# A change to a kernel

A Trainium2 kernel in Tile. Each change is traced through the code before it is run; then its result is given, and at the end why.

## The inputs

From the reference program:

~~~python
D_MODEL = 1024
BATCH = 1
SEQ = 1024
DEPTH = 1
CHUNK = 64
LEFT_CHUNKS = 8
BAND = (LEFT_CHUNKS + 1) * CHUNK
ATT_HEADS = 8
ATT_HEAD_DIM = 64
ATT_WIDTH = ATT_HEADS * ATT_HEAD_DIM
MAX_REL = 128
LRU_WIDTH = D_MODEL
LRU_BLOCKS = 16
LRU_BLOCK = LRU_WIDTH // LRU_BLOCKS
CONV_WIDTH = 4
LRU_C = 8.0
D_FF = 2816
N_SUB = 3
EPS = 1e-6
PROJ_SIZES = (ATT_WIDTH, ATT_WIDTH, ATT_WIDTH, LRU_WIDTH, LRU_WIDTH, D_MODEL, D_MODEL)
PROJ_WIDTH = sum(PROJ_SIZES)
kernel_name = "hybrid_chunked_attn_rglru_macaron_block"
_drawn_inputs = setup_inputs
def setup_inputs(seed: int = 0) -> dict:
    key = jax.random.key(seed)
    ks = jax.random.split(key, 24)
    L, D, F, W = DEPTH, D_MODEL, D_FF, LRU_WIDTH
    nrm = lambda k, shape, fan_in: jax.random.normal(k, shape, jnp.float32) * (fan_in ** -0.5)
    u = jax.random.uniform(ks[20], (L, W), jnp.float32, 0.9, 0.999)
    p = u ** (1.0 / LRU_C)
    lam = jnp.log(p) - jnp.log1p(-p)
    return {
        "x": jax.random.normal(ks[0], (BATCH, SEQ, D), jnp.float32),
        "c": jax.random.normal(ks[1], (BATCH, D), jnp.float32),
        "w_ada": nrm(ks[2], (L, D, N_SUB * 3 * D), D) * 0.5,
        "b_ada": 0.02 * jax.random.normal(ks[3], (L, N_SUB * 3 * D), jnp.float32),
        "norm_pre": 1.0 + 0.05 * jax.random.normal(ks[4], (L, N_SUB, D), jnp.float32),
        "norm_post": 1.0 + 0.05 * jax.random.normal(ks[5], (L, N_SUB, D), jnp.float32),
        "ffn1_w_gu": nrm(ks[6], (L, D, 2 * F), D),
        "ffn1_w_down": nrm(ks[7], (L, F, D), F),
        "w_in": nrm(ks[8], (L, D, PROJ_WIDTH), D),
        "rel_bias": 0.5 * jax.random.normal(ks[9], (L, ATT_HEADS, 2 * MAX_REL + 1), jnp.float32),
        "conv_w": nrm(ks[10], (L, CONV_WIDTH, W), CONV_WIDTH),
        "conv_b": 0.02 * jax.random.normal(ks[11], (L, W), jnp.float32),
        "lru_wa": nrm(ks[12], (L, LRU_BLOCKS, LRU_BLOCK, LRU_BLOCK), LRU_BLOCK),
        "lru_ba": 0.02 * jax.random.normal(ks[13], (L, W), jnp.float32),
        "lru_wx": nrm(ks[14], (L, LRU_BLOCKS, LRU_BLOCK, LRU_BLOCK), LRU_BLOCK),
        "lru_bx": 0.02 * jax.random.normal(ks[15], (L, W), jnp.float32),
        "lru_lambda": lam,
        "w_att_o": nrm(ks[16], (L, ATT_WIDTH, D), ATT_WIDTH),
        "w_rec_o": nrm(ks[17], (L, W, D), W),
        "w_out": nrm(ks[18], (L, D, D), D),
        "ffn2_w_gu": nrm(ks[19], (L, D, 2 * F), D),
        "ffn2_w_down": nrm(ks[21], (L, F, D), F),
    }
def setup_inputs(seed=0):
    import zlib
    import numpy as np
    out = dict(_drawn_inputs(seed))
    spreads = {}
    factors = {'norm_post': 3.156, 'rel_bias': 3.193, 'conv_b': 3.043, 'lru_ba': 26.935, 'lru_bx': 8.0}
    for name, (base, spread) in spreads.items():
        noise = np.random.default_rng([zlib.crc32(name.encode()), seed]).standard_normal(out[name].shape)
        drawn = base * np.exp(spread * noise) if base else spread * noise
        out[name] = __import__('jax').numpy.asarray(drawn.astype(out[name].dtype))
    for name, factor in factors.items():
        out[name] = (out[name] * factor).astype(out[name].dtype)
    return out
~~~

## The kernel

This version passes the check below. Parts that the changes do not touch are left out, as marked.

~~~python
from contextlib import ExitStack
from functools import partial
from types import SimpleNamespace
import concourse.bass as bass
import concourse.tile as tile
from concourse import mybir
from concourse.masks import make_identity
from concourse._compat import with_exitstack
F32 = mybir.dt.float32
F32R = mybir.dt.float32r
BF16 = mybir.dt.bfloat16
AF = mybir.ActivationFunctionType
ALU = mybir.AluOpType
PE_ENGINE = mybir.EngineType.PE
CORE_ENGINES = {PE_ENGINE, mybir.EngineType.DVE, mybir.EngineType.Activation, mybir.EngineType.Pool}
ALL_ENGINES = {
    mybir.EngineType.PE, mybir.EngineType.DVE, mybir.EngineType.Activation, mybir.EngineType.Pool, mybir.EngineType.SP
}
PSUM = bass.MemoryType.PSUM
DRAM = bass.MemoryType.DRAM
P = 128
S = 1024
D = 1024
KB = D // P
SB = S // P
DFF = 2816
NF = DFF // P
HEADS = 8
HD = 64
AW = 512
EPS = 1e-6
# ... lines 32 to 44 stand in the diff
def kernel_body(
    ctx: ExitStack,
    tc: tile.TileContext,
    x, c, w_ada, b_ada, norm_pre, norm_post, ffn1_w_gu, ffn1_w_down, w_in, rel_rows,
    conv_w, conv_b, lru_wa, lru_ba, lru_wx, lru_bx, lru_lambda, w_att_o, w_rec_o,
    w_out, ffn2_w_gu, ffn2_w_down, out,
    upto: int = 3,
):
    nc = tc.nc
    x = x[0]
    out = out[0]
    w_ada = w_ada[0]
    w_in = w_in[0]
    cpool = ctx.enter_context(tc.tile_pool(name="cpool", bufs=1))
    hpool = ctx.enter_context(tc.tile_pool(name="hpool", bufs=16))
    wpool = ctx.enter_context(tc.tile_pool(name="wpool", bufs=4))
    pool = ctx.enter_context(tc.tile_pool(name="pool", bufs=1))
    dpool = ctx.enter_context(tc.tile_pool(name="dpool", bufs=1, space=DRAM))
    cnt = [0]
    tmp = [None]
    def nm(s):
        cnt[0] += 1
        return f"{s}_{cnt[0]}"
    def t4(name, dtype=F32, shape=(P, 1024)):
        return pool.tile(list(shape), dtype, tag="t4", bufs=22, name=nm(name))
    def tu(name, dtype=F32, shape=(P, 1024)):
        return tmp[0].tile(list(shape), dtype, tag="u", bufs=3, name=nm(name))
    def tv(name, shape=(P, 512)):
        return tmp[0].tile(list(shape), F32, tag="v", bufs=2, name=nm(name))
    def small(name, n=1):
        return cpool.tile([P, n], F32, tag=f"small{n}", bufs=12 if n == 1 else 2, name=nm(name))
    ident = cpool.tile([P, P], F32, name="ident")
    make_identity(nc, ident)
    ones_r = cpool.tile([P, P], F32R, name="ones_r")
    nc.vector.tensor_scalar(ones_r, ident, 0.0, 1.0, op0=ALU.mult, op1=ALU.add)
    ones = ones_r.bitcast(F32)
    nhalf = cpool.tile([P, 1], F32, name="nhalf")
    nc.vector.memset(nhalf, -0.5)
    ps = [None]
    nbank = [6]
    def bank(name):
        return ps[0].tile([P, 512], F32, tag="ps", bufs=nbank[0], name=nm(name))
    tr_home = ["tr"]
    def trbank(name):
        if tr_home[0] == "ps":
            return bank(name)
        return ps[0].tile([P, 512], F32, tag="tr", bufs=2, name=nm(name))
    colsA = cpool.tile([P, 104], F32, name="colsA")
    colsB = cpool.tile([P, 64], F32, name="colsB")
    def load_columns():
        rowsC = tu("rowsC", shape=(P, P))
        nc.sync.dma_start(rowsC[0:8, :], c.rearrange("o (k p) -> (o k) p", p=P))
        rowsA = tu("rowsA", shape=(P, P))
        nc.sync.dma_start(rowsA[0:72, :], b_ada.rearrange("o (k p) -> (o k) p", p=P))
        nc.sync.dma_start(rowsA[72:96, :], norm_pre.rearrange("o s (k p) -> (o s k) p", p=P))
        pa = trbank("pa")
        nc.tensor.transpose(pa[:, 0:8], rowsC[0:8, :], ident[0:8, 0:8])
        nc.scalar.activation(c_act, pa[:, 0:8], AF.Silu)
        nc.tensor.transpose(pa[:, 8:104], rowsA[0:96, :], ident[0:96, 0:96])
        nc.vector.tensor_copy(colsA[:, 8:104], pa[:, 8:104])
        nc.vector.tensor_scalar(colsA[:, 16:24], colsA[:, 16:24], 1.0, None, op0=ALU.add)
    def load_columns_b():
        rowsB = tu("rowsB", shape=(P, P))
        nc.scalar.dma_start(rowsB[0:32, :], conv_w.rearrange("o j (k p) -> (o j k) p", p=P))
        for i, v in enumerate((conv_b, lru_ba, lru_bx, lru_lambda)):
            nc.scalar.dma_start(rowsB[32 + 8 * i : 40 + 8 * i, :], v.rearrange("o (k p) -> (o k) p", p=P))
        yield
        yield
        yield
        pb = trbank("pb")
        nc.tensor.transpose(pb[:, 0:64], rowsB[0:64, :], ident[0:64, 0:64])
        nc.vector.tensor_copy(colsB, pb[:, 0:64])
        yield
    def split(raw, hi, lo, eng=None):
        nc.scalar.copy(hi, raw)
        (eng or nc.vector).tensor_tensor(lo, raw, hi.bitcast(F32), op=ALU.subtract)
    def prep(src, shape, eng=None, spare=False):
        raw = wpool.tile(shape, F32, tag="raw", bufs=3, name=nm("raw"))
        nc.sync.dma_start(raw, src)
        if spare:
            hi, lo = t4("wh", F32R, shape), t4("wl", F32R, shape)
        else:
            hi = wpool.tile(shape, F32R, tag="wh", bufs=4, name=nm("wh"))
            lo = wpool.tile(shape, F32R, tag="wl", bufs=4, name=nm("wl"))
# ... lines 129 to 152 left out
    BANK = "needs a bank"
    def ada_acc(v, alloc):
        acc = alloc("acc")
        for k in range(KB):
            if raw_home[0] == "t4":
                raw = t4("rawa")
            elif raw_home[0] == "u":
                raw = tu("rawa")
            else:
                raw = wpool.tile([P, 1024], F32, tag="raw", bufs=3, name=nm("rawa"))
# ... lines 163 to 172 left out
    def ada_cols(v):
        acc = None
        for acc in ada_acc(v, tu):
# ... lines 176 to 194 left out
    def ada_load(j):
        raws = []
        for half in range(2):
            raw = t4("rawa", shape=(P, 4, 2, P))
# ... lines 199 to 231 left out
    def ada_gate(sub, res_w, alloc=tu):
# ... lines 233 to 239 left out
        bb = tu("bb")
        nc.sync.dma_start(bb, brow(b_ada[0, v * D : (v + 1) * D]))
        for h in range(2):
            sl = slice(h * 512, (h + 1) * 512)
            ah, al = (tmp[0].tile([P, 512], F32R, tag="junk", bufs=2, name=nm("acch")) for _ in range(2))
# ... lines 245 to 250 left out
        bb2 = tu("bb2")
# ... lines 252 to 257 left out
    at = [None]
    def bg(n=1, banks=True):
        for _ in range(n):
            while bgq and (banks or at[0] is not BANK):
                try:
                    at[0] = next(bgq[0])
# ... lines 264 to 277 left out
    def new_h():
        hh = [hpool.tile([P, S], F32R, tag="h", bufs=16, name=nm("hh")) for _ in range(KB)]
        hl = [hpool.tile([P, S], F32R, tag="h", bufs=16, name=nm("hl")) for _ in range(KB)]
# ... lines 281 to 284 left out
    def evac_h(sub, sh, k, pt, hh, hl, on_act, with_lo=True, eng=None):
# ... lines 286 to 288 left out
        h32 = tv("h32")
# ... lines 290 to 302 left out
    class Epilogue:
# ... lines 304 to 307 left out
        def fetch(self, sb, alloc=tu):
# ... lines 309 to 342 left out
        def drain(self, n, **kw):
            for _ in range(min(n, len(self.ready))):
                half, k = self.ready.pop(0)
                self.make(half, [self.y[half * 4 + i] for i in range(4)], (k,), **kw)
        def finish(self, head, wait=HEAD_WAIT):
            for i, _ in enumerate(head):
                if i >= wait or (self.ready and self.ready[0][0] == 0):
                    self.drain(1)
                if i == 0:
                    self.update(SB - 3)
                    self.update(SB - 2)
                    self.norm(SB - 3)
                if i == 2:
                    self.update(SB - 1)
                    self.norm(SB - 2)
                if i == 5:
                    self.norm(SB - 1)
            self.drain(KB)
        def push_last(self, sb, y, pd):
# ... lines 362 to 366 left out
            junk = [tmp[0].tile([P, D], BF16, tag="junk", bufs=2, name=nm("junk")) for _ in range(2)]
# ... lines 368 to 380 left out
    def mm3(dst, w, kk, xhk, xlk, sh, first, last):
        sl = slice(sh * 512, (sh + 1) * 512)
        wh, wl = w
        nc.tensor.matmul(dst, wh[:, kk, :], xhk[:, sl], start=first, stop=False)
        nc.tensor.matmul(dst, wh[:, kk, :], xlk[:, sl], start=False, stop=False)
        nc.tensor.matmul(dst, wl[:, kk, :], xhk[:, sl], start=False, stop=last)
    def proj(w, xh, xl, shs=(0, 1), n=KB):
        dst = [bank("pj") for _ in shs]
# ... lines 389 to 392 left out
    ORDER = (1, 2, 6, 5, 7, 3, 4)
    def ffn(sub, w_gu, w_down, hh, hl, xin, xout):
# ... lines 395 to 398 left out
        direct = DIRECT[sub]
# ... lines 400 to 403 left out
        def gate_mul(fb, sh, pg, pu, alloc):
            a32 = alloc("a32", shape=(P, 512))
# ... lines 406 to 408 left out
        def load(fb, i):
            if fb >= NF or (fb, i) in wts or (fb, i) in raws:
                return
            spare = fb == 2 and sub == 0
            shape = [P, KB, P]
            if spare or fb > direct and i == 1:
                raw = t4("sr", F32, shape)
            elif fb == 1 and sub == 0:
                raw = tu("sr", F32, shape)
            else:
                raw = wpool.tile(shape, F32, tag="raw", bufs=3, name=nm("raw"))
            c0 = i * DFF + fb * P
            nc.sync.dma_start(raw, w_gu[:, c0 : c0 + P].rearrange("(k p) n -> p k n", p=P))
            raws[fb, i] = raw, spare
        def cut(fb, i):
            if (fb, i) not in raws:
                return
            raw, spare = raws.pop((fb, i))
            shape = [P, KB, P]
            if spare:
                hi, lo = t4("sh", F32R, shape), t4("sl", F32R, shape)
            else:
                hi = wpool.tile(shape, F32R, tag="wh", bufs=4, name=nm("wh"))
                lo = wpool.tile(shape, F32R, tag="wl", bufs=4, name=nm("wl"))
            split(raw, hi, lo, nc.gpsimd if fb < direct and sub == 0 or fb == 1 else nc.vector)
            wts[fb, i] = hi, lo
        def part(fb, sh, k):
            for i in range(2):
                if k == 0:
                    acc[fb, sh, i] = bank("pj")
                mm3(acc[fb, sh, i], wts[fb, i], k, hh[k], hl[k], sh, k == 0, k == KB - 1)
        def finish(fb, sh, alloc=None):
            gate_mul(fb, sh, acc.pop((fb, sh, 0)), acc.pop((fb, sh, 1)), alloc or tv)
        def fetch_raw():
            for i in range(2):
                load(0, i)
            load(1, 0)
        def fetch(n):
            for fb in range(n):
                for i in range(2):
                    load(fb, i)
                    cut(fb, i)
        hs, dif = {}, {}
        def sums():
            recon = {}
            def whole(kk):
                if kk < 4:
                    recon[kk] = top, bot = t4("top"), t4("bot")
                    for dst, k in ((top, kk), (bot, kk + 4)):
                        nc.gpsimd.tensor_tensor(dst, hh[k].bitcast(F32), hl[k].bitcast(F32), op=ALU.add)
            whole(0)
            yield
            for kk in range(4):
                top, bot = recon.pop(kk)
                w_, x_, y_, z_ = top[:, h1], top[:, h2], bot[:, h1], bot[:, h2]
                def high(i, s32):
                    hs[i, kk] = t4("hs", F32R, (P, 2, 512))
                    nc.scalar.copy(hs[i, kk][:, 0], s32)
                def low(i, s32):
                    t = hs[i, kk]
                    nc.vector.tensor_tensor(t[:, 1], s32, t[:, 0].bitcast(F32), op=ALU.subtract)
                s1, s2 = tv("hsum"), tv("hsum")
                nc.vector.tensor_tensor(s1, x_, w_, op=ALU.subtract)
                high(5, s1)
                whole(kk + 1)
                nc.vector.tensor_tensor(s2, z_, s1, op=ALU.subtract)
                high(6, s2)
                yield
                low(5, s1)
                nc.vector.tensor_tensor(y_, y_, s2, op=ALU.subtract)
                high(4, y_)
                yield
                low(6, s2)
                nc.vector.tensor_tensor(z_, z_, x_, op=ALU.subtract)
                yield
                low(4, y_)
                dif[kk] = z_
                yield
        def differences(kk):
            nc.scalar.copy(hh[kk][:, h2], dif[kk])
            nc.vector.tensor_tensor(hl[kk][:, h2], dif[kk], hh[kk][:, h2].bitcast(F32), op=ALU.subtract)
        summing = sums()
        def sum_step(n=1):
            for _ in range(n):
                next(summing, None)
        def moving(i, kk):
            if i in (4, 5, 6):
                t = hs[i, kk]
                return t[:, 0], t[:, 1]
            k, sl = {1: (kk, h1), 2: (kk + 4, h1), 3: (kk + 4, h2), 7: (kk, h2)}[i]
            return hh[k][:, sl], hl[k][:, sl]
        mixed, first_sum = {}, {}
        first_of = [None]
        def mix(fb, i):
            if fb >= NF:
                return
            g, u = raws[fb, 0][0], raws[fb, 1][0]
            a, b, c, e = g[:, :4], g[:, 4:], u[:, :4], u[:, 4:]
# ... lines 507 to 513 stand in the diff
            src = {1: a, 2: b, 6: a, 5: s1, 7: c, 3: b, 4: e}[i]
            if i == 6:
                pool(a, s1, a, ALU.subtract)
            tag = ("wh", "wl")[ORDER.index(i) % 2]
            t = wpool.tile([P, 2, 4, P], F32R, tag=tag, bufs=4, name=nm("wm"))
            nc.scalar.copy(t[:, 0], src)
            nc.vector.tensor_tensor(t[:, 1], src, t[:, 0].bitcast(F32), op=ALU.subtract)
            if i == 6:
                pool(b, b, a, ALU.subtract)
            mixed[fb, i] = t
        def product(fb, i, dst, first, last):
            t = mixed.pop((fb, i))
            for kk in range(4):
                xh, xl = moving(i, kk)
                nc.tensor.matmul(dst, t[:, 0, kk, :], xh, start=first and kk == 0, stop=False, skip_group_check=True)
                nc.tensor.matmul(dst, t[:, 0, kk, :], xl, start=False, stop=False, skip_group_check=True)
                nc.tensor.matmul(dst, t[:, 1, kk, :], xh, start=False, stop=last and kk == 3, skip_group_check=True)
        def block(fb, after):
            act, uv, pp = t4("act"), t4("mixes"), tu("pp", shape=(P, 512))
            low, upp, u, v = act[:, h1], act[:, h2], uv[:, h1], uv[:, h2]
            chain, b2 = bank("psX"), bank("psY")
            def vec(out, p, q, op=ALU.add):
                nc.vector.tensor_tensor(out, p, q, op=op)
            def run(i, dst, first):
                product(fb, i, dst, first, True)
            run(1, chain, True)
            nc.scalar.copy(u, chain)
            after(1)
            run(2, b2, True)
            vec(u, b2, u)
            nc.scalar.activation(low, u, AF.Silu)
            after(2)
            run(6, chain, False)
            nc.scalar.copy(v, chain)
            after(6)
            b3 = bank("psZ")
            run(5, b3, True)
            nc.scalar.copy(pp, b3)
            after(5)
            run(7, chain, False)
            vec(pp, chain, pp)
            after(7)
            run(3, b3, False)
            vec(v, b3, v)
            nc.scalar.activation(upp, v, AF.Silu)
            vec(upp, upp, pp, ALU.mult)
            after(3)
            run(4, chain, False)
            vec(low, low, chain, ALU.mult)
            after(4)
            nc.sync.dma_start(act_d[fb * P : (fb + 1) * P, :], act)
            if fb % 2 == 0:
                first_of[0] = act
            elif fb - 1 >= direct:
                kept[fb - 1, fb] = first_of[0], act
        def head():
            for fb in range(2):
                for k in range(KB):
# ... lines 572 to 613 stand in the diff
            load(direct + 1, 1)
            for fb in range(direct, NF):
                def after(i):
                    mix(fb + 1, i)
                    next(jobs, None)
                    if i == 3:
                        if next(early, BANK) is BANK and sub == 0:
                            raw_home[0] = "u"
                            bg(1)
                            raw_home[0] = "raw"
                    if fb == NF - 1 and i in ORDER[4:]:
                        units.fetch(ORDER[4:].index(i) + 1)
                ready[0] = fb
                block(fb, after)
                for i in range(2):
                    raws.pop((fb + 1, i), None)
                    load(fb + 2, i)
            ready[0] = NF
        PAIRS = NF // 2
        STREAM = (1, 2, 6, 5, 7, 3, 4)
        act_of = {1: (act_d, 0, 0), 2: (act_d, 1, 0), 4: (act_d, 1, 1), 6: (act_s, 0, 0),
                  7: (act_s, 0, 1), 3: (act_s, 1, 0), 5: (act_s, 1, 1)}
        down_of = {1: (w_down, 0, 0), 2: (w_down, 1, 0), 3: (w_down, 1, 1), 5: (down_s, 0, 0),
                   7: (down_s, 0, 1), 4: (down_s, 1, 0), 6: (down_s, 1, 1)}
        ready = [0]
        def rows(t, fb):
            return t[fb * P : (fb + 1) * P, :]
        kept = {}
        def pair_load(j, weights):
            if not weights and (2 * j, 2 * j + 1) in kept:
                return kept.pop((2 * j, 2 * j + 1))
            src = w_down if weights else act_d
            top, bot = t4("top"), t4("bot")
            nc.sync.dma_start(top, rows(src, 2 * j))
            nc.sync.dma_start(bot, rows(src, 2 * j + 1))
            return top, bot
        def pair_steps(j, weights, top, bot):
            t1, t2, b1, b2 = top[:, h1], top[:, h2], bot[:, h1], bot[:, h2]
            add, sub_ = ALU.add, ALU.subtract
            if weights:
                return (t1, t2, t1, sub_), (t2, b2, t2, sub_), (b2, b2, t1, sub_), (b1, b1, b2, sub_)
            return (b2, t2, b2, add), (t2, t1, t2, sub_), (t1, b2, t1, sub_), (b1, b1, t1, sub_)
        def all_sums():
            reload_ = [j for j in range(PAIRS) if 2 * j < direct]
            todo = [(j, True) for j in range(PAIRS)]
            for n, j in enumerate(reload_):
                todo.insert(2 * n + 2, (j, False))
            later = [j for j in range(PAIRS) if j not in reload_]
            n, loaded, ending = 0, [], []
            def step(hurry=False):
                nonlocal n
                n += 1
                while ending and (hurry or ending[0][0] + 2 <= n):
                    _, dst, j, tiles = ending.pop(0)
                    for k in range(2):
                        nc.scalar.dma_start(rows(dst, 2 * j + k), tiles[k])
                if todo and not loaded and not ending:
                    loaded.append((*todo[0], *pair_load(*todo.pop(0))))
            step()
            yield
            yield
            while todo or loaded or later:
                if later and ready[0] > 2 * later[0] + 1:
                    j = later.pop(0)
                    job = j, False, *pair_load(j, False)
                elif loaded:
                    job = loaded.pop()
                else:
                    step()
                    yield
                    continue
                for o, p, q, op in pair_steps(*job):
                    nc.gpsimd.tensor_tensor(o, p, q, op=op)
# ... lines 687 to 691 left out
        class Units:
# ... lines 693 to 699 left out
            def load(self, n):
                while self.loaded < min(n, len(self.order)):
                    p, j = self.order[self.loaded]
                    if self.loaded % 2 and p in STREAM[:4]:
                        raw = t4("rawd", F32, (P, 2, 512))
                    else:
                        raw = wpool.tile([P, 2, 512], F32, tag="raw", bufs=3, name=nm("rawd"))
                    for o, (t, k, half) in enumerate((act_of[p], down_of[p])):
                        nc.sync.dma_start(raw[:, o], rows(t, 2 * j + k)[:, (h1, h2)[half]])
                    self.raws[p, j] = raw
                    self.loaded += 1
            def fetch(self, n):
                self.load(n)
# ... lines 713 to 722 left out
            def take(self, p, j, ahead):
                n = self.order.index((p, j)) + 1
                self.load(n + ahead + (2 if p in STREAM[:3] else 0))
# ... lines 726 to 728 left out
        def down_phase(make, ahead):
# ... lines 730 to 740 left out
            yacc = {}
            def copy(sb, sl, src):
                if sb not in yacc:
                    yacc[sb] = t4("yacc")
                nc.scalar.copy(yacc[sb][:, sl], src)
            def add(sb, sl, src):
                nc.vector.tensor_tensor(yacc[sb][:, sl], yacc[sb][:, sl], src, op=ALU.add)
            reads = {
                1: ((copy, 0, h1),), 2: ((add, 0, h1),), 6: ((copy, 0, h2),),
                5: ((copy, half, h2), (add, 0, h2)), 7: ((add, half, h2),), 3: ((add, 0, h2),),
            }
            chain = [bank("px"), bank("px"), trbank("px"), trbank("px")]
            tr_home[0], raw_home[0] = "ps", "t4"
            for p in STREAM[:-1]:
                own = p in (1, 6, 7)
                dst = chain if own else [bank("pv") for _ in range(4)]
                for j in range(PAIRS):
                    ops = units.take(p, j, 3)
                    for i in range(half):
                        mm(dst[i], i, ops, j == 0 and p not in (6, 7), j == PAIRS - 1)
                    next(jobs, None)
                    bg(1, own)
                if p == 2:
                    for _ in jobs:
                        pass
                if p == 6:
                    bg_flush()
                    raw_home[0] = "raw"
                if p == 7:
                    for n in range(half):
                        epi.fetch(n, tu if n < 3 else t4)
                    epi.fetch(SB - 1, t4)
                for op, sb0, sl in reads[p]:
                    for i in range(half):
                        op(sb0 + i, sl, dst[i])
            p = STREAM[-1]
            for j in range(KEPT_FROM):
                ops = units.take(p, j, 3)
                for i in range(half):
                    mm(chain[i], i, ops, False, False)
                if j == 0:
                    units.fetch(len(units.order))
                puts, updates, norms = FIRST_HALF[j]
                for n in puts:
                    epi.put(n, yacc[n])
                for n in updates:
                    epi.update(n)
                for n in norms:
                    epi.norm(n)
            last_steps = {4: ((), (), 0), 5: ((4,), (), 3), 6: ((5,), (4,), 5), 7: ((6,), (5,), KB)}
            for i in range(half):
                sb = half + i
                for j in range(KEPT_FROM, PAIRS):
                    mm(chain[i], i, units.got[p, j], False, j == PAIRS - 1)
                if tail and i == half - 1:
                    epi.push_last(sb, yacc[sb], chain[i])
                    break
                copy(sb, h1, chain[i])
                epi.put(sb, yacc[sb])
                updates, norms, n_out = last_steps[sb]
                for n in updates:
                    epi.update(n)
                for n in norms:
                    epi.norm(n)
                if ahead:
                    ahead.fetch(i + 1)
                    epi.drain(n_out, on_act=(1, 1))
                epi.fetch(sb + 1)
            tr_home[0] = "tr"
            if ahead:
                epi.finish(ahead.head(), L_WAIT)
        def run(make, next_phase=None, started=0):
            with tc.manual_schedule(engines=CORE_ENGINES):
# ... lines 814 to 820 stand in the diff
    lru = {}
    def lru_constants():
        lam = colsB[:, 56:64]
        def col(n):
            return cpool.tile([P, KB], F32, name=f"sp_{n}")
        ax, ee, den, s_, s2, pl = (col(n) for n in ("ax", "ee", "den", "s", "s2", "pl"))
        base = col("base")
        nc.vector.memset(base, 2.718281828459045)
        v = nc.vector
        v.tensor_scalar(ax, lam, -1.0, None, op0=ALU.mult)
        v.tensor_tensor(ax, ax, lam, op=ALU.min)
        nc.gpsimd.tensor_tensor(ee, base, ax, op=ALU.pow)
        yield
        v.tensor_scalar(den, ee, 2.0, None, op0=ALU.add)
        v.reciprocal(den, den)
        v.tensor_tensor(s_, ee, den, op=ALU.mult)
        v.tensor_tensor(s2, s_, s_, op=ALU.mult)
        v.tensor_scalar(pl, s2, 1.0 / 15, 1.0 / 13, op0=ALU.mult, op1=ALU.add)
        for q in (11, 9, 7, 5, 3, 1):
            v.tensor_tensor(pl, pl, s2, op=ALU.mult)
            v.tensor_scalar(pl, pl, 1.0 / q, None, op0=ALU.add)
        v.tensor_tensor(pl, pl, s_, op=ALU.mult)
        v.tensor_scalar(ax, lam, -1.0, 0.0, op0=ALU.mult, op1=ALU.max)
        v.scalar_tensor_tensor(pl, pl, 2.0, ax, op0=ALU.mult, op1=ALU.add)
        cp, cm, ha, hx = (col(n) for n in ("cp", "cm", "ha", "hx"))
        v.tensor_scalar(cp, pl, 4.0, None, op0=ALU.mult)
        v.tensor_scalar(cm, pl, -4.0, None, op0=ALU.mult)
        v.tensor_scalar(ha, colsB[:, 40:48], 0.5, None, op0=ALU.mult)
        v.tensor_scalar(hx, colsB[:, 48:56], 0.5, None, op0=ALU.mult)
        lru.update(cp=cp, cm=cm, ha=ha, hx=hx)
    def mixer_constants():
        yield from load_columns_b()
        yield from lru_constants()
        yield
    def lru_phase(hh, hl, tail):
        rec_h, rec_l = [], []
        def gate_w(b):
            raw = wpool.tile([P, 2, P], F32, tag="raw", bufs=3, name=nm("rawg"))
            nc.gpsimd.memset(raw, 0.0)
            for i, w in enumerate((lru_wa, lru_wx)):
                for j in range(2):
                    nc.sync.dma_start(raw[j * HD : (j + 1) * HD, i, j * HD : (j + 1) * HD], w[0, 2 * b + j])
            hi = wpool.tile([P, 2, P], F32R, tag="wh", bufs=4, name=nm("gh"))
            lo = wpool.tile([P, 2, P], F32R, tag="wl", bufs=4, name=nm("gl"))
            split(raw, hi, lo)
            return hi, lo
        def xr_part(b, sh, pj, st):
            sl = slice(sh * 512, (sh + 1) * 512)
            if sh == 0:
                st["xr"], st["xc"] = tu("xr"), t4("xc")
            nc.scalar.copy(st["xr"][:, sl], pj)
            nc.scalar.activation(
                st["xc"][:, sl], pj, AF.Identity,
                bias=colsB[:, 32 + b : 33 + b], scale=colsB[:, 24 + b : 25 + b],
            )
        def conv(b, st):
            xr, xc = st["xr"], st["xc"]
            for d in (1, 2, 3):
                col = (3 - d) * 8 + b
                nc.vector.scalar_tensor_tensor(
                    xc[:, d:], xr[:, : S - d], colsB[:, col : col + 1], xc[:, d:], op0=ALU.mult, op1=ALU.add
                )
            st["xh"], st["xl"] = [], []
            for sh in range(2):
                sl = slice(sh * 512, (sh + 1) * 512)
                h = tmp[0].tile([P, 512], F32R, tag="v", bufs=2, name=nm("xch"))
                l = tmp[0].tile([P, 512], F32R, tag="junk", bufs=2, name=nm("xcl"))
                nc.scalar.copy(h, xc[:, sl])
                nc.vector.tensor_tensor(l, xc[:, sl], h.bitcast(F32), op=ALU.subtract)
                st["xh"].append(h)
                st["xl"].append(l)
        def yr_part(b, sh, pj, st):
            sl = slice(sh * 512, (sh + 1) * 512)
# ... lines 894 to 896 left out
            if sh == 1:
                st["g"] = tu("g")
# ... lines 899 to 932 left out
        st = [dict() for _ in range(KB)]
# ... lines 934 to 953 left out
        def rest():
            for kind, part in (("x", xr_part), ("y", yr_part)):
                (pj,) = proj(wts.got[kind, 0], hh, hl, (1,))
                part(0, 1, pj, st[0])
# ... lines 958 to 982 left out
    def rec_out_phase(hh, hl, rec_h, rec_l, wts, part):
        def gate(n):
            tg = tu("tg")
# ... lines 986 to 989 left out
        for n in range(KB):
# ... lines 991 to 998 left out
            nc.sync.dma_start(part[n * P : (n + 1) * P, :], tg)
            bg(4)
        bg_flush()
    def att_phase(hh, hl, wts0, tg_dram, n_ga):
# ... lines 1003 to 1009 left out
        ):
# ... lines 1011 to 1081 left out
            def vproj(half, out_t):
                vt = []
                for sp in range(4):
                    pv = bank("pv")
                    for j in range(2):
                        tk = slice((2 * sp + j) * P, (2 * sp + j + 1) * P)
                        dst = pv[:, j * 256 : (j + 1) * 256]
                        for k in range(KB):
                            wh, wl = wts["v", half, k // 4]
                            kk = k % 4
                            for i, (a, b) in enumerate(((hh, wh), (hh, wl), (hl, wh))):
                                nc.tensor.matmul(
                                    dst, a[k][:, tk], b[:, kk, :], start=k == 0 and i == 0, stop=k == KB - 1 and i == 2
# ... lines 1095 to 1205 left out
            def weight_of(p):
                return sum({"qk": 96.0, "v": 96.0, "ga": 48.0}[k] for k, _ in plan[p])
            with tc.manual_schedule(engines={PE_ENGINE}):
                load_bias(0)
                for _ in qk(0, qkt):
                    pass
                pe_next = scores(units[0])
                for _ in vproj(0, vts):
# ... lines 1214 to 1216 left out
                def fill(share):
                    nonlocal gen, credit
                    credit += share
                    while gen is not None and credit > 0:
                        try:
                            credit -= next(gen)
# ... lines 1223 to 1257 left out
    def merge_phase(hh, hl, att_h, att_l, tg_dram, n_ga, part):
# ... lines 1259 to 1270 left out
        def gate(n):
            tg = tu("tga")
# ... lines 1273 to 1279 left out
        for i, n in enumerate(order):
            tg = nxt
            pr = tu("part")
            nc.sync.dma_start(pr, part[n * P : (n + 1) * P, :])
# ... lines 1284 to 1295 left out
    def out_phase(mh, ml, xin, xout, make, ahead):
# ... lines 1297 to 1318 left out
        def group(sh, dh, between):
            po = [bank("po") for _ in range(4)]
# ... lines 1321 to 1329 left out
        with tc.manual_schedule(engines=CORE_ENGINES):
# ... lines 1331 to 1353 left out
            epi.finish(ahead.head())
    def startup(f1, hh, hl):
# ... lines 1356 to 1359 left out
        def ld(*items):
            for it in items:
# ... lines 1362 to 1366 left out
                else:
                    f1.load(it[1], it[2])
# ... lines 1369 to 1403 left out
        f1.cut(0, 0)
# ... lines 1405 to 1409 left out
        chain_seq(1, 1)
        f1.cut(0, 1)
        f1.part(0, 0, 0)
        mv(1)
        f1.cut(1, 0)
        h = h_act(0, 1)
        h_lo(0, 1, h)
        trans(0, 2)
        f1.part(0, 0, 1)
        ld(("w", 2, 0), ("w", 2, 1), ("a", 3), ("a", 4))
        f1.cut(1, 1)
        chain(2, 0)
        chain(2, 1)
        f1.part(1, 0, 0)
        mv(2)
        h = h_act(0, 2)
        h_lo(0, 2, h)
        f1.part(1, 0, 1)
        trans(0, 3)
        ld(("a", 5))
        f1.cut(2, 0)
        chain(3, 0)
        chain(3, 1)
        f1.cut(2, 1)
        f1.part(0, 0, 2)
        f1.part(1, 0, 2)
        mv(3)
        h = h_act(0, 3)
        ld(("a", 6))
        chain(4, 0)
        h_lo(0, 3, h)
        chain(4, 1)
        f1.part(2, 0, 0)
        f1.part(2, 0, 1)
        f1.part(2, 0, 2)
        trans(0, 4)
        chain(5, 0)
        later = {3: [("a", 7), ("x", 4), ("x", 5)], 4: [("x", 6), ("x", 7)], 5: [("w", 3, 0)], 6: [("w", 3, 1)]}
        for j in range(3, KB):
            f1.part(0, 0, j)
            if j + 1 < KB:
                mv(j + 1)
                h = h_act(0, j + 1)
            ld(*later.get(j, ()))
            if j + 2 < KB:
                chain(j + 2, 1)
            if j + 1 < KB:
                h_lo(0, j + 1, h)
            if j + 3 < KB:
                chain(j + 3, 0)
            if j in (3, 4):
                for sb in (2 * j - 2, 2 * j - 1):
                    mean_x(sb)
            if j in (4, 5):
                for sb in (2 * j - 4, 2 * j - 3):
                    norm_x(sb, True)
            if j == 7:
                h_lo(1, 0, h_act(1, 0, True))
            f1.part(1, 0, j)
            f1.part(2, 0, j)
            if j + 2 < KB:
                trans(0, j + 2)
            else:
                trans(1, j - 6)
        f1.finish(0, 0, tu)
        h_lo(1, 1, h_act(1, 1, True))
        trans(1, 2)
        for k in range(KB):
            f1.part(0, 1, k)
            if k + 2 < KB:
                h_lo(1, k + 2, h_act(1, k + 2, k % 2 == 0))
            if k < 2:
                f1.finish(k + 1, 0, tu)
# ... lines 1483 to 1492 stand in the diff
        for h in range(HEADS):
            row = rel_rows[h : h + 1, :]
            src = bass.AP(tensor=row.tensor, offset=row.offset, ap=[[0, P], [1, 767]])
            nc.sync.dma_start(relrep[h : h + 1, :].rearrange("o (r t) -> (o r) t", t=767), src)
    x1 = dpool.tile([S, D], F32, name="x1")
    x2 = dpool.tile([S, D], F32, name="x2")
    early = mixer_constants()
    with tc.tile_pool(name="psA", bufs=1, space=PSUM) as psA, tc.tile_pool(name="tmpA", bufs=1) as tmpA:
        ps[0], tmp[0] = psA, tmpA
        with tc.manual_schedule(engines=ALL_ENGINES):
            hh, hl = new_h()
            f1 = ffn(0, ffn1_w_gu, ffn1_w_down, hh, hl, x, out if upto == 1 else x1)
            startup(f1, hh, hl)
        skew_bias_rows()
        bgq.extend([ada_gate(0, 0.5), ada_cols(3), ada_cols(4)])
        if upto == 1:
            f1.run(None, None, 3)
            return
        nxt = new_h()
        lru_run = lru_phase(*nxt, rec_specs())
        f1.run(lambda sh, xhs, ks, **kw: make_h(1, sh, xhs, *nxt, ks, **kw), lru_run, 3)
        hh, hl = nxt
        rec_h, rec_l, wts = lru_run.rest()
        part = dpool.tile([D, S], F32, name="part")
        tg_dram = dpool.tile([D, S], F32, name="tg_dram")
        bgq.extend([ada_cols(6), ada_cols(7), ada_gate(1, 1.0), ada_gate(2, 0.5)])
        rec_out_phase(hh, hl, rec_h, rec_l, wts, part)
    n_ga = sum(GATES)
    att_h, att_l = att_phase(hh, hl, wts, tg_dram, n_ga)
    with tc.tile_pool(name="psB", bufs=1, space=PSUM) as psB, tc.tile_pool(name="tmpC", bufs=1) as tmpC:
        ps[0], tmp[0] = psB, tmpC
        nbank[0] = 6
        load_gate(1)
        mh, ml = merge_phase(hh, hl, att_h, att_l, tg_dram, n_ga, part)
        nxt = new_h()
        f2 = ffn(2, ffn2_w_gu, ffn2_w_down, *nxt, x2, out)
        out_phase(mh, ml, x1, x2, lambda sh, xhs, ks: make_h(2, sh, xhs, *nxt, ks), f2)
        load_gate(2)
        f2.run(None, None, 2)
_INS = ['x', 'c', 'w_ada', 'b_ada', 'norm_pre', 'norm_post', 'ffn1_w_gu', 'ffn1_w_down', 'w_in', 'rel_rows',
        'conv_w', 'conv_b', 'lru_wa', 'lru_ba', 'lru_wx', 'lru_bx', 'lru_lambda', 'w_att_o', 'w_rec_o',
        'w_out', 'ffn2_w_gu', 'ffn2_w_down']
_OUTS = [((1, 1024, 1024), 'float32')]
def _layout(inputs):
    import numpy as _np
    d = {k: _np.ascontiguousarray(v) for k, v in inputs.items()}
    rb = d.pop("rel_bias")[0]
    far = _np.repeat(rb[:, 256:257], 512, axis=1)
    d["rel_rows"] = _np.ascontiguousarray(_np.concatenate([far, rb[:, 255:0:-1]], axis=1))
    return d
def kernel(**inputs):
    import concourse.bacc as _bacc
    import concourse.tile as _tile
    import numpy as _np
    from concourse import mybir as _mybir
    from concourse.bass_utils import run_bass_kernel_spmd as _run
    data = _layout(inputs)
    nc = _bacc.Bacc("TRN2", target_bir_lowering=False, num_devices=1, dynamic_dma_scratch_size=1024)
    arrays, args = {}, []
    for name in _INS:
        a = data[name]
        arrays[f"in_{name}_dram"] = a
        args.append(nc.dram_tensor(f"in_{name}_dram", a.shape, _mybir.dt.from_np(a.dtype), kind="ExternalInput").ap())
    for i, (shape, dtype) in enumerate(_OUTS):
        dt = _mybir.dt.from_np(_np.dtype(dtype))
        args.append(nc.dram_tensor(f"out_{i}_dram", shape, dt, kind="ExternalOutput").ap())
    with _tile.TileContext(nc) as tc:
        kernel_body(tc, *args)
    r = _run(nc, [arrays], core_ids=[0])
    got = tuple(r.results[0][f"out_{i}_dram"] for i in range(len(_OUTS)))
    return got[0]
~~~

## The check

Each version is built for the chip and then run in the instruction-level simulator with its race detector on. The run must end, and the outputs must be finite and agree with the reference within bounds. A version can fail by a data race, a semaphore race, a deadlock, NaN or inf, wrong values, a read of memory that it has not written, or a refusal by the build. The simulator fills memory that was never written with NaN and refuses most reads of bytes that still belong to an earlier tile. Tile gives a tile its slot at its first write; tiles of one tag take their slots in the order in which the code first writes them, while other ready work may be reordered; a deadlock over slots is found when the kernel is built.

## Change 1, to the kernel above

~~~diff
--- before.py
+++ after.py
@@ -32,13 +32,12 @@
 NEG = -1e30
 HEAD_WAIT = 8
 LATE = 6
-FIRST_NEEDS = (1,) * 8
 L_WAIT = 11
 SHARE = (3, 4, 4, 5, 5)
 LEFT = 40.0
 GATES = (2, 0, 2, 4)
 NORM_ACT = ()
-DIRECT = {0: 4, 2: 3}
+DIRECT = {0: 3, 2: 2}
 KEPT_FROM = 5
 FIRST_HALF = (((0, 1), (), ()), ((2, 3), (0,), ()), ((), (1, 2), ()), ((), (3,), (0, 1)), ((), (), (2, 3)))
 @with_exitstack
@@ -507,7 +506,7 @@
             def pool(out, p, q, op):
                 nc.gpsimd.tensor_tensor(out, p, q, op=op)
             if i == 1:
-                s1 = first_sum[fb] = tv("wsum", shape=(P, 4, P))
+                s1 = first_sum[fb] = (tu if fb == direct else tv)("wsum", shape=(P, 4, P))
                 pool(s1, c, e, ALU.add)
                 pool(c, a, c, ALU.subtract)
             s1 = first_sum[fb]
@@ -572,42 +571,31 @@
                     part(fb, 0, k)
                     yield
                 finish(fb, 0)
+            for i in range(2):
+                load(direct, i)
             for fb in range(2):
                 for k in range(KB):
                     part(fb, 1, k)
                     sum_step()
+                    if fb == 1 and direct == 2:
+                        need_step(k)
                 finish(fb, 1)
+        def first_needs():
+            for i in ORDER[:4]:
+                mix(direct, i)
+                yield
+            sum_step(100)
+            for kk in range(4):
+                differences(kk)
+                yield
+            for i in ORDER[4:]:
+                mix(direct, i)
+                yield
+        needs = first_needs()
+        def need_step(k):
+            if k % 2 == 1:
+                next(needs)
         def up_phase(started):
-            for fb in range(started, direct):
-                for i in range(2):
-                    load(fb, i)
-                    cut(fb, i)
-            for i in range(2):
-                load(direct, i)
-            for fb in range(started, direct):
-                for k in range(KB):
-                    part(fb, 0, k)
-                    sum_step()
-                finish(fb, 0)
-            def first_needs():
-                sum_step(100)
-                for i in ORDER[:4]:
-                    mix(direct, i)
-                    yield
-                for kk in range(4):
-                    differences(kk)
-                    yield
-                for i in ORDER[4:]:
-                    mix(direct, i)
-                    yield
-            needs = first_needs()
-            for fb in range(started, direct):
-                for k in range(KB):
-                    part(fb, 1, k)
-                    if fb == direct - 1 and k < len(FIRST_NEEDS):
-                        for _ in range(FIRST_NEEDS[k]):
-                            next(needs)
-                finish(fb, 1)
             for _ in needs:
                 pass
             load(direct + 1, 0)
@@ -814,7 +802,7 @@
                 up_phase(started)
                 down_phase(make, next_phase)
         return SimpleNamespace(
-            run=run, load=load, cut=cut, part=part, finish=finish, sum_step=sum_step,
+            run=run, load=load, cut=cut, part=part, finish=finish, sum_step=sum_step, need_step=need_step,
             fetch_raw=fetch_raw, fetch=fetch, head=head,
         )
     C_Q, C_K, C_V, C_XR, C_YR, C_GA, C_GR = 0, 512, 1024, 1536, 2560, 3584, 4608
@@ -1483,10 +1471,14 @@
             if k + 3 < KB:
                 trans(1, k + 3)
         f1.finish(0, 1)
+        for i in range(2):
+            f1.load(3, i)
         for fb in (1, 2):
             for k in range(KB):
                 f1.part(fb, 1, k)
-                f1.sum_step()
+                f1.sum_step(2 if fb == 1 and k >= 4 else 1)
+                if fb == 2:
+                    f1.need_step(k)
             f1.finish(fb, 1)
     relrep = dpool.tile([HEADS, P * 767], F32, name="relrep")
     def skew_bias_rows():
~~~

### Trace

1. The hunks, in order.
   - Constants: `FIRST_NEEDS` goes, and `DIRECT` becomes `{0: 3, 2: 2}`. It feeds the spare/`cut` choice, `reload_`, `kept` and the block range.
   - `mix`: `first_sum` for `fb == direct` moves from tag "v" (2 slots) to tag "u" (3 slots).
   - `head`: loads `raws[direct, 0..1]` (tag "raw") and calls `need_step`. `first_needs`, now at ffn level, runs four mixes first, then `sum_step(100)`, `differences` and three mixes. `up_phase` loses its direct blocks.
   - Namespace: exports `need_step`.
   - `startup`: `f1.load(3, i)`, `sum_step(2)` for part of fb 1, and `need_step` in fb 2.

2. Is every direct block still computed?
   - For sub 0, startup does fb 0, 1, 2 in both halves, and `f1.run(..., 3)` gives `started = direct = 3`. The removed loops `range(3, 3)` would be empty.
   - For sub 2, `head` does fb 0 and 1, and `f2.run(None, None, 2)` meets `direct = 2`.
   - Blocks then start at 3 and 2. No fb is missed or doubled.

3. Are the raws there for `mix(direct, 1)`, which reads `raws[fb, 0][0]`?
   - Sub 0: `later` loads ("w", 3, 0) at j=5 and ("w", 3, 1) at j=6. The new `f1.load(3, i)` returns at `(fb, i) in raws`.
   - Sub 2: `head` loads fb 2 before the sh=1 loop. `fb > direct and i == 1` is 2 > 2, false, so both land in tag "raw".
   - `part` of fb 0 and 1 needs their `wts`, so those raws have been cut by then. Two of three slots are taken, `load(direct + 1, 0)` takes the third, and i=1 goes to t4.

4. Trips of the generator. `need_step` advances at k=1, 3, 5, 7, giving mix 1, 2, 6, 5.
   - `first_needs` yields 4 + 4 + 3 = 11 times, so four bare `next` calls cannot exhaust it. `up_phase` drains the rest.
   - For sub 0, `head`'s `direct == 2` is false; for sub 2, startup is not run. Neither advances twice.
   - `need_step` and `needs` are bound in `ffn` before `head` is iterated.

5. Could `differences` overwrite `hh[kk][:, h2]` before the direct products read it? `part(fb, 1, k)` reads exactly columns 512..1023. All four `differences` now come in `up_phase`, after the last `part`, and `sum_step(100)` precedes them. Tile records the PE reads and orders the later writes. `dif[3]` is set on the 17th step: startup gives 8 + 4 + 8 = 20, and `head` gives 16, with the 17th from `sum_step(100)`.

6. Tag "v", two slots. Step 2 + 4kk allocates `s1` and `s2`; their last reads are in steps 3 + 4kk and 4 + 4kk.
   - `finish(fb, 1)` uses `tv`, so the two sums may not both have their reader still to come.
   - Startup fb 1 ends after 12 steps: kk=2's third step, with `low(6, s2)` issued. Fb 2 ends after all steps.
   - `head` ends fb 0 after 8 steps and fb 1 after 16, both third steps. All four points are clear.
   - A wsum in "v" would have collided here; it sits in "u".

7. Tag "u". `s1` is born at mix 1 and last read at mix 5, k=7, inside the same loop. Startup's `f1.finish(k + 1, 0, tu)` calls are in the fb 0 loop, earlier. In `head`, the Epilogue updates and norms finish by i=5. Its slot returns before `load_gate(2)` or `ada_gate` follow.

8. Tags "wh" and "wl", four slots each, 4 KiB per partition for both `[P, 8, 128]` and `[P, 2, 4, 128]`.
   - Sub 0: fb 0 and 1 hold four of each; fb 2 is spare in t4. At fb 2, k=1, all four are released by earlier matmuls. Mixes 1, 6 take wh; 2, 5 take wl.
   - Sub 2: at fb 1, k=1, only fb 0's two of each are free. Mixes 1, 6 and 2, 5 need exactly two of each. Mixes 7, 3, 4 come after fb 1's last `part`. No wait points forward, so no cycle under `CORE_ENGINES`.

9. Tag t4, 22 slots. Sums peak at 12 `hs`, 4 `bot` and 1 `top`, so 17. Fb 2's spare weights add 4, making 21. The earlier rate already reached step 15, where the last `hs` is written, during fb 2, so the peak does not rise. Mixes take no t4.

10. Reload pairs. For sub 0, `2 * j < 3` gives j = 0, 1, and pair 1 reads act_d rows of fb 2 and 3. Row 3 is now written by `block(3)`'s closing DMA. Can `pair_load(1, False)` be issued inside block 3's seven `next(jobs)`?
   - `todo` is w0, w1, a0, w2, a1, so a1 is the fifth load.
   - `step` loads only with `loaded` and `ending` empty, and `ending` waits for `ending[0][0] + 2 <= n`. Lines 687 to 691 are left out. The printed loop gives the first load on trip 1 and its work on trip 3; four further loads with such gaps pass trip 7.
   - This is also the shape sub 2 had with direct 3, where row 3 came from its first block.
   - Row 3 is therefore traced as written first.

11. `kept`. Sub 0: fb 3 is odd and `2 >= 3` fails, so `first_of[0] = None` is unused; pairs start at (4, 5). Sub 2: fb 2 sets `first_of`, fb 3 gives (2, 3), and `later` starts at 1, matching `ready[0] > 3`. Each later pair comes from `kept`.

12. One more block in sub 0 advances `early` and `bg(1)` once more: six early yields, so 13 background steps rather than 12. Most hold `acc` and a raw in "u" beside `pp`, three tiles. `ada_gate`'s yield points are left out; the rest resumes in `down_phase`, which flushes at p == 6. No printed line shows a cycle.

13. Engines and numbers. The moved `mix` does GpSimd adds and subtracts on SBUF, ScalarE copies and VectorE subtracts; none touches PSUM, which the Trainium skill bars to GpSimd. One more block per FFN uses the seven-product form with the same three-term split, as the others do, so the error grows little.

14. Weighing. The riskiest access is pair 1's read of act_d row 3, closed by a1 being the fifth load. Next are the exact two-slot fit in "wh"/"wl", closed by fb 0's last `part`, and the "v" slots, closed by the third-step boundaries. The remaining doubt lies in the unprinted background yields. The forecast is a pass.

Verdict before the run: it passes the check (chance of passing: 82 in 100).

### Result

The version passed the check. It also gave the right result on a Trainium2 chip.

## Why change 1 passed

A near version deadlocked:

~~~text
DeadlockException: Deadlock detected!
Tile raw_2328_13289 (needed by I-13290, InstDMACopy from kernel.py::420) is waiting for a slot of tag 'raw' of pool 'wpool' (bufs=3); all of that tag's slots are held by raw_2263_12918, raw_2264_12920, raw_2308_13145.
Tile hsum_2297_13085 (needed by I-13089, InstTensorTensor from kernel.py::473) is waiting for a slot of tag 'v' of pool 'tmpC' (bufs=2); all of that tag's slots are held by hsum_2296_13084, wsum_2292_13044.
If the tiles on a line above must be live at the same time, raise bufs= for their tag or give some of them another tag.
  line 1551, in kernel: with _tile.TileContext(nc) as tc:
~~~

From that version to this one:

~~~diff
--- before.py
+++ after.py
@@ -507,5 +507,5 @@
                 nc.gpsimd.tensor_tensor(out, p, q, op=op)
             if i == 1:
-                s1 = first_sum[fb] = tv("wsum", shape=(P, 4, P))
+                s1 = first_sum[fb] = (tu if fb == direct else tv)("wsum", shape=(P, 4, P))
                 pool(s1, c, e, ALU.add)
                 pool(c, a, c, ALU.subtract)
~~~

The tightest point is tag "v" (two slots) in the second FFN, whose temporary pool is `tmpC`. In `head`, `sum_step()` runs before `need_step(k)`, and during fb 1 the sum generator takes steps 9 to 16.

Step 10 at k=1 takes both `hsum` tiles for kk=2, then mix 1 creates `wsum`. Mix 5, the last reader of `wsum`, comes only at k=7. In between, step 14 at k=5 takes `s1, s2 = tv("hsum"), tv("hsum")` for kk=3.

With `wsum` in "v", `s1` gets the other slot and `s2` has none. `s1` is released only after `low(5, s1)`, which follows the write of `s2` in the code, and mix 5 comes later still. The message names exactly this: `hsum_2297_13085` waits while `hsum_2296_13084` and `wsum_2292_13044` hold the slots. The 'raw' line is likely a consequence, since the direct raws are not released until the later mixes have run.

`(tu if fb == direct else tv)` puts the direct block's `wsum` in "u", leaving both "v" slots to the sums. Later blocks keep "v", because `sum_step(100)` has finished the sums by then. The rule comes from the message and the slot order of the check.

The trace in hindsight. The forecast was right. Step 6 decided it, but it tested only the ends of the fb loops. Its "A wsum in "v" would have collided here" misplaces the collision: `wsum` is last read at k=7, before `finish(fb, 1)`, so the four listed points are clear of it. The collision is at k=5 of fb 1 in `head`, where step 14 wants two "v" slots. Step 14 of the trace ranked pair 1's read first, while the near run failed on "v".

Steps 10 and 12 rested partly on left-out lines (the load spacing, the yields of `ada_gate`). The result settles both for this build and run. The other recounts hold: 11 yields, 17 sum steps, 13 background steps against 12, a1 as fifth load. Step 1 is wrong on one detail without effect: `spare = fb == 2 and sub == 0` does not depend on `DIRECT`, which feeds the `fb > direct and i == 1` test in `load` and the engine choice in `cut`.

To carry over. When a generator's steps are interleaved with another that shares a tag, list each tile's first write and last read across the whole interleaving, including mid-loop trips, and count the slots live at every allocation.
